# A change to a kernel

A Trainium2 kernel in Tile. Each change is traced through the code before it is run; then its result is given, and at the end why.

## The inputs

From the reference program:

~~~python
D_MODEL = 1024
BATCH = 1
SEQ = 256
DEPTH = 2
N_MIXERS = 2
MOBA_HEADS = 16
MOBA_HEAD_DIM = D_MODEL // MOBA_HEADS
MOBA_BLOCK = 256
MOBA_TOPK = 3
MOBA_QCHUNK = 128
GMLP_EXPAND = 6
GMLP_DV = GMLP_EXPAND * D_MODEL // 2
GMLP_GROUPS = 8
GMLP_GROUP_DIM = GMLP_DV // GMLP_GROUPS
GMLP_CHUNK = 128
MOE_GROUPS = 8
MOE_EXPERTS_PER_GROUP = 8
MOE_EXPERTS = MOE_GROUPS * MOE_EXPERTS_PER_GROUP
MOE_TOPK = 2
MOE_D_EXPERT = D_MODEL // 4
MOE_ROW_BLOCK = 128
LN_EPS = 1e-5
DEEPNORM_ALPHA = (2.0 * DEPTH) ** 0.25
DEEPNORM_BETA = (8.0 * DEPTH) ** -0.25
N_MOBA_LAYERS = (DEPTH + 1) // 2
N_GMLP_LAYERS = DEPTH // 2
kernel_name = "hybrid_moba_gmlp_hmoe_deepnorm"
_drawn_inputs = setup_inputs
def setup_inputs(seed: int = 0) -> dict:
    key = jax.random.key(seed)
    ks = jax.random.split(key, 24)
    D, E, F = D_MODEL, MOE_EXPERTS, MOE_D_EXPERT
    nrm = lambda k, shape, s: jax.random.normal(k, shape, jnp.float32) * s
    return {
        "x": nrm(ks[0], (BATCH, SEQ, D), 1.0),
        "moba_w_qkv": nrm(ks[1], (N_MOBA_LAYERS, D, 3 * D), D ** -0.5),
        "moba_w_o": nrm(ks[2], (N_MOBA_LAYERS, D, D), D ** -0.5 * DEEPNORM_BETA),
        "gmlp_w_in": nrm(ks[3], (N_GMLP_LAYERS, D, 2 * GMLP_DV), D ** -0.5),
        "gmlp_b_in": nrm(ks[4], (N_GMLP_LAYERS, 2 * GMLP_DV), 0.02),
        "gmlp_ln_g": 1.0 + nrm(ks[5], (N_GMLP_LAYERS, GMLP_DV), 0.02),
        "gmlp_ln_b": nrm(ks[6], (N_GMLP_LAYERS, GMLP_DV), 0.02),
        "gmlp_w_s": nrm(ks[7], (N_GMLP_LAYERS, GMLP_GROUPS, GMLP_CHUNK, GMLP_CHUNK), GMLP_CHUNK ** -0.5),
        "gmlp_b_s": 1.0 + nrm(ks[8], (N_GMLP_LAYERS, GMLP_GROUPS, GMLP_CHUNK), 0.02),
        "gmlp_w_out": nrm(ks[9], (N_GMLP_LAYERS, GMLP_DV, D), GMLP_DV ** -0.5 * DEEPNORM_BETA),
        "ln1_g": 1.0 + nrm(ks[10], (DEPTH, D), 0.02),
        "ln1_b": nrm(ks[11], (DEPTH, D), 0.02),
        "ln2_g": 1.0 + nrm(ks[12], (DEPTH, D), 0.02),
        "ln2_b": nrm(ks[13], (DEPTH, D), 0.02),
        "moe_w_grp": nrm(ks[14], (DEPTH, D, MOE_GROUPS), D ** -0.5),
        "moe_b_grp": nrm(ks[15], (DEPTH, MOE_GROUPS), 0.01),
        "moe_w_rt": nrm(ks[16], (DEPTH, D, E), D ** -0.5),
        "moe_b_rt": nrm(ks[17], (DEPTH, E), 0.01),
        "moe_w1": nrm(ks[18], (DEPTH, E, D, F), D ** -0.5),
        "moe_w3": nrm(ks[19], (DEPTH, E, D, F), D ** -0.5),
        "moe_w2": nrm(ks[20], (DEPTH, E, F, D), F ** -0.5 * DEEPNORM_BETA),
    }
def setup_inputs(seed=0):
    import zlib
    import numpy as np
    out = dict(_drawn_inputs(seed))
    spreads = {}
    factors = {'gmlp_b_in': 7.782,
     'gmlp_ln_g': 38.866,
     'gmlp_ln_b': 37.2,
     'gmlp_b_s': 28.008,
     'moe_b_grp': 27.353,
     'moe_b_rt': 23.525}
    for name, (base, spread) in spreads.items():
        noise = np.random.default_rng([zlib.crc32(name.encode()), seed]).standard_normal(out[name].shape)
        drawn = base * np.exp(spread * noise) if base else spread * noise
        out[name] = __import__('jax').numpy.asarray(drawn.astype(out[name].dtype))
    for name, factor in factors.items():
        out[name] = (out[name] * factor).astype(out[name].dtype)
    return out
~~~

## The kernel

This version passes the check below. Parts that the changes do not touch are left out, as marked.

~~~python
from contextlib import ExitStack
import concourse.bass as bass
import concourse.tile as tile
from concourse import mybir
from concourse._compat import with_exitstack
from concourse.masks import make_identity
F32 = mybir.dt.float32
BF16 = mybir.dt.bfloat16
I32 = mybir.dt.int32
AF = mybir.ActivationFunctionType
OP = mybir.AluOpType
AX = mybir.AxisListType
PSUM = bass.MemoryType.PSUM
SP = mybir.EngineType.SP
P = 128
D = 1024
T = 256
NT = T // P
KC = D // P
DEPTH = 2
HEADS = 16
DV = 3072
NCH = DV // P
GG = 8
# ... lines 25 to 45 stand in the diff
    psB = ctx.enter_context(tc.tile_pool(name="psB", bufs=2, space=PSUM))
# ... lines 47 to 55 stand in the diff
    flip = [0]
    def copy(o, i):
        flip[0] ^= 1
        if flip[0]:
# ... lines 60 to 70 stand in the diff
    nc.gpsimd.memset(maskc, 0.0)
# ... lines 72 to 169 stand in the diff
                        r = slice(64 * j, 64 * j + 64)
                        nc.tensor.matmul(ss[j][:, o:o + n], qT[r, c, q * P:(q + 1) * P], kT[r, c, :n],
                                         start=True, stop=True)
                po = bank(psY, "Y")
                pts = []
                for j in range(2):
                    p = att2.tile([P, 384], F32, tag="p", name="p")
                    m = att2.tile([P, 2], F32, tag="m", name="m")
                    nc.vector.tensor_add(p, ss[j][:, :384], maskc)
                    nc.vector.tensor_reduce(m[:, 0:1], p[:, :P], axis=AX.X, op=OP.max, negate=True)
                    nc.vector.tensor_reduce(m[:, 1:2], p[:, P:], axis=AX.X, op=OP.max, negate=True)
                    l = att2.tile([P, 2], F32, tag="l", name="l")
                    nc.scalar.activation(p[:, :P], p[:, :P], AF.Exp, bias=m[:, 0:1], accum_out=l[:, 0:1])
                    nc.scalar.activation(p[:, P:], p[:, P:], AF.Exp, bias=m[:, 1:2], accum_out=l[:, 1:2])
                    nc.vector.reciprocal(l, l)
                    nc.vector.tensor_scalar(p[:, :P], p[:, :P], l[:, 0:1], None, op0=OP.mult)
                    nc.vector.tensor_scalar(p[:, P:], p[:, P:], l[:, 1:2], None, op0=OP.mult)
                    pp = bank(psY, "Y")
                    for i in range(3):
                        nc.tensor.transpose(pp[:, i * P:(i + 1) * P], p[:, i * P:(i + 1) * P], ident)
                    pt = att2.tile([P, 384], F32, tag="pt", name="pt")
                    nc.scalar.copy(pt, pp[:, :384])
# ... lines 192 to 258 stand in the diff
                for j in range(2):
                    i = 2 * i2 + j
                    g = i // 3
                    pu = bank(psA, "A")
                    for kc in range(KC):
                        nc.tensor.matmul(pu[:, :T], w[:, kc, j * P:(j + 1) * P], xT[:, kc, :],
                                         start=(kc == 0), stop=(kc == KC - 1))
                    u = gm2.tile([P, T], F32, tag="u", name="u")
                    nc.scalar.activation(u, pu[:, :T], AF.Gelu, bias=cols[:, 0, i:i + 1])
                    cc = gm2.tile([P, P], F32, tag="cc", name="cc")
                    nc.vector.scalar_tensor_tensor(cc, rs[:, g, :], cols[:, 2, i:i + 1], bs[:, g, :],
# ... lines 270 to 299 stand in the diff
                nc.vector.tensor_add(lg[:, a, :], ps[:, :72], br)
            def bc(v, n):
                return v[:, :, None].to_broadcast([P, NT, n])
            def over(c, n):
# ... lines 304 to 309 stand in the diff
            def first_max(vals, m, rev, idx, n, name):
                tmp = new(n, name + "t")
                oh = new(n, name)
                nc.vector.tensor_tensor(tmp, vals, bc(m, n), op=OP.is_equal)
                nc.vector.tensor_mul(tmp, tmp, over(rev, n))
                nc.vector.tensor_reduce(idx, tmp, axis=AX.X, op=OP.max)
                nc.vector.tensor_tensor(oh, over(rev, n), bc(idx, n), op=OP.is_equal)
                return oh
            nc.vector.tensor_reduce(gm, gl, axis=AX.X, op=OP.max)
            dg = new(EG, "dg")
            nc.vector.tensor_tensor(dg, gl, bc(gm, EG), op=OP.subtract)
            nc.scalar.activation(dg, dg, AF.Exp)
            nc.vector.tensor_reduce(se, dg, axis=AX.X, op=OP.add)
            og = first_max(gl, gm, rev8, ig, EG, "og")
            pen = new(EG, "pen")
            nc.vector.tensor_scalar(pen, og, -1.0, -NEG, op0=OP.add, op1=OP.mult)
            em = new(NE, "em")
            for a in range(NT):
                em4 = em[:, a, :].rearrange("p (g e) -> p g e", g=EG)
                nc.vector.tensor_tensor(em4, el[:, a, :].rearrange("p (g e) -> p g e", g=EG),
                                        og[:, a, :, None].to_broadcast([P, EG, EG]), op=OP.mult)
                nc.vector.tensor_tensor(em4, em4, pen[:, a, :, None].to_broadcast([P, EG, EG]), op=OP.add)
            nc.vector.tensor_reduce(m1, em, axis=AX.X, op=OP.max)
            o1 = first_max(em, m1, rev64, i1, NE, "o1")
            em2 = new(NE, "em2")
            nc.vector.scalar_tensor_tensor(em2, o1, NEG, em, op0=OP.mult, op1=OP.add)
            nc.vector.tensor_reduce(m2, em2, axis=AX.X, op=OP.max)
            o2 = first_max(em2, m2, rev64, i2, NE, "o2")
            nc.vector.tensor_sub(e2, m2, m1)
            nc.scalar.activation(e2, e2, AF.Exp)
# ... lines 340 to 356 stand in the diff
            cnt, ex, base, end, p1, p2, nk = (q[:, i:i + 1] for i in range(7))
            nc.vector.tensor_copy(cnt, pc[:NE, 0:1])
            gt = mr.tile([NE, 8], F32, name="gt")
            nc.vector.tensor_scalar(gt, thr, cnt, None, op0=OP.is_lt)
            nc.vector.tensor_reduce(nk, gt, axis=AX.X, op=OP.add)
# ... lines 362 to 379 stand in the diff
            rank = new(NE, "rank")
            nc.vector.tensor_copy(rank, pr[:, :2 * NE].rearrange("p (a e) -> p a e", a=NT))
            sl = new(NE, "sl")
            nc.vector.scalar_tensor_tensor(sl, rank, float(CAP), over(d12[:, NE:], NE), op0=OP.is_lt, op1=OP.mult)
            nc.vector.tensor_add(sl, sl, over(d12[:, :NE], NE))
            nc.vector.tensor_add(sl, sl, rank)
            sm = []
            for oh, s in ((o1, s1), (o2, s2)):
                nc.vector.tensor_mul(oh, oh, sl)
                nc.vector.tensor_reduce(s, oh, axis=AX.X, op=OP.add)
                m = new(NBT, f"sm{len(sm)}")
                nc.vector.tensor_tensor(m, over(nib, NBT), bc(s, NBT), op=OP.add)
                sm.append(m)
# ... lines 393 to 431 stand in the diff
                        kc = 4 * k4 + k
                        for a in range(NT):
# ... lines 434 to 521 stand in the diff
        return np.ascontiguousarray(a)
    x = np.asarray(i["x"])[0]
    wqkv = np.asarray(i["moba_w_qkv"])[0]
    wo = np.asarray(i["moba_w_o"])[0]
    win = np.asarray(i["gmlp_w_in"])[0]
    wout = np.asarray(i["gmlp_w_out"])[0]
    bin_ = np.asarray(i["gmlp_b_in"])[0]
    w1, w3, w2 = (np.asarray(i[k]) for k in ("moe_w1", "moe_w3", "moe_w2"))
    o = {
        "x": c(x),
        "xT": c(x.T.reshape(KC, P, T).transpose(1, 0, 2)),
        "wqkv": c(wqkv.reshape(KC, P, 3, 4, 256).transpose(3, 2, 1, 0, 4)).reshape(12, P, 2048),
        "wo": c(wo.reshape(4, 2, P, D).transpose(0, 2, 1, 3)).reshape(4, P, 2048),
        "wu": c(win[:, :DV].reshape(KC, P, 12, 256).transpose(2, 1, 0, 3)).reshape(12, P, 2048),
        "wv": c(win[:, DV:].reshape(2, 4, P, 6, 512).transpose(3, 0, 2, 1, 4)).reshape(12, P, 2048),
        "wout": c(wout.reshape(12, 2, P, D).transpose(0, 2, 1, 3)).reshape(12, P, 2048),
        "gb_v": c(bin_[DV:]),
        "gcols": c(np.stack([bin_[:DV].reshape(NCH, P).T, np.asarray(i["gmlp_ln_g"])[0].reshape(NCH, P).T,
                             np.asarray(i["gmlp_ln_b"])[0].reshape(NCH, P).T], axis=1)),
        "gb_s": c(np.asarray(i["gmlp_b_s"])[0].reshape(GG * P)),
        "gw_s": c(np.asarray(i["gmlp_w_s"])[0].transpose(2, 0, 1)),
        "wr": c(np.concatenate([np.asarray(i["moe_w_grp"]), np.asarray(i["moe_w_rt"])], axis=2)
                .reshape(DEPTH, KC, P, 72).transpose(0, 2, 1, 3)),
        "br": c(np.concatenate([np.asarray(i["moe_b_grp"]), np.asarray(i["moe_b_rt"])], axis=1)),
        "w13": c(np.stack([w1.reshape(DEPTH, NE, 2, 4, P, 256), w3.reshape(DEPTH, NE, 2, 4, P, 256)], axis=5)
                 .transpose(0, 2, 1, 4, 3, 5, 6)).reshape(DEPTH, 2, NE, P, 2048),
        "w2": c(w2.reshape(DEPTH, NE, 2, P, D).transpose(0, 1, 3, 2, 4)).reshape(DEPTH, NE, P, 2048),
    }
    for k in ("ln1_g", "ln1_b", "ln2_g", "ln2_b"):
        o[k] = c(np.asarray(i[k]))
    return o
def kernel(**inputs):
# ... lines 554 to 557 left out
    t = {k: nc.dram_tensor(f"in_{k}", a.shape, mybir.dt.from_np(a.dtype), kind="ExternalInput").ap()
         for k, a in arrays.items()}
    out = nc.dram_tensor("out_0", (T, D), F32, kind="ExternalOutput").ap()
# ... lines 561 to 563 left out
    return r.results[0]["out_0"].reshape(1, T, D)
~~~

## The check

Each version is built for the chip and then run in the instruction-level simulator with its race detector on. The run must end, and the outputs must be finite and agree with the reference within bounds. A version can fail by a data race, a semaphore race, a deadlock, NaN or inf, wrong values, a read of memory that it has not written, or a refusal by the build. The simulator fills memory that was never written with NaN and refuses most reads of bytes that still belong to an earlier tile. Tile gives a tile its slot at its first write; tiles of one tag take their slots in the order in which the code first writes them, while other ready work may be reordered; a deadlock over slots is found when the kernel is built.

## Change 1, to the kernel above

~~~diff
--- before.py
+++ after.py
@@ -25,21 +25,23 @@
 NE = 64
 EG = 8
 CAP = 32
-NB = NE // 4
-NBT = 20
+ND = 1
+NMAIN = NE - ND
+NB = -(-NMAIN // 4)
+NTAIL = 4
+NBT = NB + NTAIL
 STAT = 8
+STARTS = [4 * b for b in range(NB)] + [NMAIN + 4 * b for b in range(NTAIL)]
 EPS = 1e-5
 ALPHA = (2.0 * DEPTH) ** 0.25
 SCALE = 64.0 ** -0.5
 NEG = -3.0e38
-RING = 14
+RING = 23
+LATE = 4
 @with_exitstack
 def trunk(ctx: ExitStack, tc: tile.TileContext, t, out):
     nc = tc.nc
     const = ctx.enter_context(tc.tile_pool(name="const", bufs=1))
-    xs = ctx.enter_context(tc.tile_pool(name="xs", bufs=2))
-    xtp = ctx.enter_context(tc.tile_pool(name="xtp", bufs=1))
-    lnp = ctx.enter_context(tc.tile_pool(name="lnp", bufs=1))
     small = ctx.enter_context(tc.tile_pool(name="small", bufs=2))
     ring = ctx.enter_context(tc.tile_pool(name="ring", bufs=RING))
     psA = ctx.enter_context(tc.tile_pool(name="psA", bufs=2, space=PSUM))
@@ -47,9 +49,13 @@
     psY = ctx.enter_context(tc.tile_pool(name="psY", bufs=4, space=PSUM))
     def bank(pool, tag):
         return pool.tile([P, 512], F32, tag=tag, name=tag)
-    def piece(src):
-        w = ring.tile([P, 2048], F32, tag="w", name="w")
-        nc.sync.dma_start(w, src)
+    def slot():
+        return ring.tile([P, 2048], F32, tag="w", name="w")
+    def piece(src, parts=1):
+        w = slot()
+        n = 2048 // parts
+        for i in range(parts):
+            nc.sync.dma_start(w[:, i * n:(i + 1) * n], src[:, i * n:(i + 1) * n])
         return w
     def row_bc(src, n):
         return bass.AP(tensor=src.tensor, offset=src.offset, ap=[[0, P], [1, n]])
@@ -60,11 +66,13 @@
             nc.vector.tensor_copy(o, i)
         else:
             nc.scalar.copy(o, i)
-    xT = xtp.tile([P, KC, T], F32, tag="xT", name="xT")
-    nc.sync.dma_start(xT, t["xT"])
-    qkv_w = [piece(t["wqkv"][i]) for i in range(3)]
-    x = xs.tile([P, NT, D], F32, tag="x", name="x")
-    nc.scalar.dma_start(x, t["x"].rearrange("(a p) d -> p a d", p=P))
+    xT = slot().rearrange("p (k t) -> p k t", k=KC)
+    wq = slot()
+    for i in range(4):
+        nc.sync.dma_start(xT[:, 2 * i:2 * i + 2, :], t["xT"][:, 2 * i:2 * i + 2, :])
+        nc.sync.dma_start(wq[:, i * 512:(i + 1) * 512], t["wqkv"][0][:, i * 512:(i + 1) * 512])
+    qkv_w = [wq] + [piece(t["wqkv"][i]) for i in range(1, 3)]
+    x = slot().rearrange("p (a d) -> p a d", a=NT)
     ident = const.tile([P, P], F32, name="ident")
     make_identity(nc, ident)
     maskc = const.tile([P, 384], F32, name="maskc")
@@ -72,98 +80,105 @@
     for c0 in (0, 256):
         nc.gpsimd.affine_select(out=maskc[:, c0:c0 + P], in_=maskc[:, c0:c0 + P], compare_op=OP.is_ge,
                                 fill=NEG, base=0, pattern=[[-1, P]], channel_multiplier=1)
-    triu = const.tile([P, P], F32, name="triu")
-    nc.gpsimd.memset(triu, 1.0)
-    nc.gpsimd.affine_select(out=triu, in_=triu, compare_op=OP.is_gt, fill=0.0, base=0,
+    triu_b = const.tile([P, P], BF16, name="triu_b")
+    nc.gpsimd.memset(triu_b, 1.0)
+    nc.gpsimd.affine_select(out=triu_b, in_=triu_b, compare_op=OP.is_gt, fill=0.0, base=0,
                             pattern=[[1, P]], channel_multiplier=-1)
-    triu_b = const.tile([P, P], BF16, name="triu_b")
-    nc.gpsimd.tensor_copy(triu_b, triu)
     ones = const.tile([P, P], F32, name="ones")
     nc.gpsimd.memset(ones, 1.0)
     ones_b = const.tile([P, P], BF16, name="ones_b")
     nc.gpsimd.memset(ones_b, 1.0)
     mhalf = const.tile([P, 1], F32, name="mhalf")
     nc.gpsimd.memset(mhalf, -0.5)
-    def iota(shape, pattern, base, mult, name):
+    def iota(out, pattern, base, mult):
+        nc.gpsimd.iota(out, pattern=pattern, base=base, channel_multiplier=mult,
+                       allow_small_or_imprecise_dtypes=True)
+    def ramp(shape, pattern, base, mult, name):
         it = const.tile(shape, F32, name=name)
-        nc.gpsimd.iota(it, pattern=pattern, base=base, channel_multiplier=mult,
-                       allow_small_or_imprecise_dtypes=True)
+        iota(it, pattern, base, mult)
         return it
-    iota_t = iota([P, T], [[1, T]], 0, 0, "iota_t")
-    rev8 = iota([P, EG], [[-1, EG]], EG, 0, "rev8")
-    rev64 = iota([P, NE], [[-1, NE]], NE, 0, "rev64")
-    nib = iota([P, NBT], [[-P, NBT]], 0, 0, "nib")
-    tokid = iota([P, NT], [[P, NT]], 0, 1, "tokid")
-    eidx = iota([NE, 1], [[0, 1]], 0, 1, "eidx")
-    thr = iota([NE, 8], [[CAP, 8]], 0, 0, "thr")
-    iota80 = iota([NE, 4 * NBT], [[1, 4 * NBT]], 0, 0, "iota80")
+    iota_t = ramp([P, T], [[1, T]], 0, 0, "iota_t")
+    rev8 = ramp([P, EG], [[-1, EG]], EG, 0, "rev8")
+    rev64 = ramp([P, NE], [[-1, NE]], NE, 0, "rev64")
+    nib = const.tile([P, NBT], F32, name="nib")
+    iota(nib[:, :NB], [[-P, NB]], 0, 0)
+    iota(nib[:, NB:], [[-P, NTAIL]], -CAP * NMAIN, 0)
+    tokid = ramp([P, NT], [[P, NT]], 0, 1, "tokid")
+    eidx = ramp([NE, 1], [[0, 1]], 0, 1, "eidx")
+    eblk = ramp([NE, 1], [[0, 1]], 1 - ND, 1, "eblk")
+    thr = ramp([NE, 8], [[CAP, 8]], 0, 0, "thr")
+    iota80 = ramp([NE, 4 * NBT], [[1, 4 * NBT]], 0, 0, "iota80")
+    dense = const.tile([NE, 1], F32, name="dense")
+    nc.vector.tensor_scalar(dense, eidx, float(ND), 1.0e4, op0=OP.is_lt, op1=OP.mult)
     stat = const.tile([NE, 1], F32, name="stat")
-    nc.vector.tensor_scalar(stat, eidx, float(STAT), None, op0=OP.is_lt)
+    nc.vector.tensor_scalar(stat, eidx, float(ND), None, op0=OP.is_ge)
+    nc.vector.scalar_tensor_tensor(stat, eidx, float(ND + STAT), stat, op0=OP.is_lt, op1=OP.mult)
+    statd = const.tile([NE, 1], F32, name="statd")
+    nc.vector.tensor_add(statd, stat, dense)
+    nc.vector.tensor_scalar(thr, thr, dense, None, op0=OP.add)
     def load_ln(g, b, l):
-        gb = lnp.tile([P, D], F32, tag="g", name="g")
-        bb = lnp.tile([P, D], F32, tag="b", name="b")
-        nc.scalar.dma_start(gb, row_bc(t[g][l], D))
-        nc.scalar.dma_start(bb, row_bc(t[b][l], D))
-        return gb, bb
-    def layer_norm(s, gb, bb):
-        g, b = gb, bb
-        st = small.tile([P, 2, 6], F32, tag="bns", name="bns")
-        for h in range(2):
-            nc.vector.bn_stats(st[:, h, :], s[:, h * 512:(h + 1) * 512])
-        mv = small.tile([P, 2], F32, tag="mv", name="mv")
-        nc.vector.bn_aggr(mv, st)
-        rstd = rsqrt(mv[:, 1:2])
-        nc.vector.scalar_tensor_tensor(s, s, mv[:, 0:1], g, op0=OP.subtract, op1=OP.mult)
-        nc.vector.scalar_tensor_tensor(s, s, rstd, b, op0=OP.mult, op1=OP.add)
+        gb = slot()
+        nc.sync.dma_start(gb[:, :D], row_bc(t[g][l], D))
+        nc.sync.dma_start(gb[:, D:], row_bc(t[b][l], D))
+        return gb
     def rsqrt(var):
         ve = small.tile([P, 1], F32, tag="ve", name="ve")
         nc.vector.tensor_scalar(ve, var, EPS, None, op0=OP.add)
         r = small.tile([P, 1], F32, tag="rs", name="rs")
         nc.gpsimd.tensor_tensor(r, ve, mhalf, op=OP.pow)
         return r
-    def residual(x, acc):
-        s = xs.tile([P, NT, D], F32, tag="x", name="s")
-        for a in range(NT):
-            for h in range(2):
-                nc.vector.scalar_tensor_tensor(s[:, a, h * 512:(h + 1) * 512], x[:, a, h * 512:(h + 1) * 512],
-                                               ALPHA, acc[a][h], op0=OP.mult, op1=OP.add)
-        return s
-    def transposed(x):
-        xT = xtp.tile([P, KC, T], F32, tag="xT", name="xT")
-        for a in range(NT):
-            for k4 in range(2):
-                ps = bank(psB, "B")
-                for k in range(4):
-                    kc = 4 * k4 + k
-                    nc.tensor.transpose(ps[:, k * P:(k + 1) * P], x[:, a, kc * P:(kc + 1) * P], ident)
-                copy(xT[:, 4 * k4:4 * k4 + 4, a * P:(a + 1) * P], ps.rearrange("p (k t) -> p k t", k=4))
-        return xT
+    def close(x, a, acc, gb, then):
+        st = small.tile([P, 2, 6], F32, tag="bns", name="bns")
+        for h in range(2):
+            s = x[:, a, h * 512:(h + 1) * 512]
+            nc.vector.scalar_tensor_tensor(s, s, ALPHA, acc[a][h], op0=OP.mult, op1=OP.add)
+            nc.vector.bn_stats(st[:, h, :], s)
+        mv = small.tile([P, 2], F32, tag="mv", name="mv")
+        nc.vector.bn_aggr(mv, st)
+        rstd = rsqrt(mv[:, 1:2])
+        for h in range(2):
+            sl = slice(h * 512, (h + 1) * 512)
+            s = x[:, a, sl]
+            nc.vector.scalar_tensor_tensor(s, s, mv[:, 0:1], gb[:, sl], op0=OP.subtract, op1=OP.mult)
+            nc.vector.scalar_tensor_tensor(s, s, rstd, gb[:, D + h * 512:D + (h + 1) * 512], op0=OP.mult, op1=OP.add)
+            then(a, h)
+    def transposer(x):
+        xT = slot().rearrange("p (k t) -> p k t", k=KC)
+        def half(a, h):
+            ps = bank(psB, "B")
+            for k in range(4):
+                kc = 4 * h + k
+                nc.tensor.transpose(ps[:, k * P:(k + 1) * P], x[:, a, kc * P:(kc + 1) * P], ident)
+            nc.scalar.copy(xT[:, 4 * h:4 * h + 4, a * P:(a + 1) * P], ps.rearrange("p (k t) -> p k t", k=4))
+        return xT, half
     def attention(xT, x):
-        with tc.tile_pool(name="att", bufs=1) as att, tc.tile_pool(name="att2", bufs=2) as att2:
-            qT = att.tile([P, KC, T], F32, name="qT")
-            kT = att.tile([P, KC, T], F32, name="kT")
-            v = att.tile([P, NT, D], F32, name="v")
-            oT = att.tile([P, KC, T], F32, name="oT")
+        with tc.tile_pool(name="att2", bufs=2) as att2:
+            oT = slot().rearrange("p (c t) -> p c t", c=KC)
             def qkv(g, w):
-                for dst, scale in ((qT, SCALE), (kT, 1.0)):
-                    wt = w[0 if dst is qT else 1].rearrange("p (k f) -> p k f", k=KC)
+                y = slot()
+                qT = y[:, 0:512].rearrange("p (c t) -> p c t", c=2)
+                kT = y[:, 512:1024].rearrange("p (c t) -> p c t", c=2)
+                v = y[:, 1024:1536].rearrange("p (a f) -> p a f", a=NT)
+                for i, dst in ((0, qT), (1, kT)):
+                    wt = w[i].rearrange("p (k f) -> p k f", k=KC)
                     for c in range(2):
                         ps = bank(psA, "A")
                         for kc in range(KC):
                             nc.tensor.matmul(ps[:, :T], wt[:, kc, c * P:(c + 1) * P], xT[:, kc, :],
                                              start=(kc == 0), stop=(kc == KC - 1))
-                        if dst is qT:
-                            nc.scalar.mul(dst[:, 2 * g + c, :], ps[:, :T], scale)
+                        if i == 0:
+                            nc.scalar.mul(dst[:, c, :], ps[:, :T], SCALE)
                         else:
-                            nc.vector.tensor_copy(dst[:, 2 * g + c, :], ps[:, :T])
+                            nc.vector.tensor_copy(dst[:, c, :], ps[:, :T])
                 wt = w[2].rearrange("p (k f) -> p k f", k=KC)
                 for a in range(NT):
                     ps = bank(psA, "A")
                     for kc in range(KC):
                         nc.tensor.matmul(ps[:, :256], xT[:, kc, a * P:(a + 1) * P], wt[:, kc, :],
                                          start=(kc == 0), stop=(kc == KC - 1))
-                    nc.scalar.copy(v[:, a, g * 256:(g + 1) * 256], ps[:, :256])
-            def heads(c):
+                    nc.scalar.copy(v[:, a, :], ps[:, :256])
+                return qT, kT, v
+            def heads(g, c, qT, kT, v):
                 ss = [bank(psB, "B") for _ in range(2)]
                 for q, n, o in ((0, P, 0), (1, T, P)):
                     for j in range(2):
@@ -192,67 +207,87 @@
                     pts.append(pt)
                 for n0, a in ((0, 0), (P, 1)):
                     for j in range(2):
-                        h = 2 * c + j
+                        f = 128 * c + 64 * j
                         rhs = pts[j][:, :T] if a == 0 else pts[j][:, T:]
-                        nc.tensor.matmul(po[64 * j:64 * j + 64, n0:T], v[:, a, h * 64:h * 64 + 64], rhs,
+                        nc.tensor.matmul(po[64 * j:64 * j + 64, n0:T], v[:, a, f:f + 64], rhs,
                                          start=(a == 0), stop=(a == 1))
-                nc.vector.tensor_copy(oT[:, c, :], po[:, :T])
+                nc.vector.tensor_copy(oT[:, 2 * g + c, :], po[:, :T])
             w = qkv_w
-            wo = []
             for g in range(4):
-                qkv(g, w)
+                y = qkv(g, w)
+                if g == 0:
+                    nc.sync.dma_start(x, t["x"].rearrange("(a p) d -> p a d", p=P))
                 if g < 3:
                     w = [piece(t["wqkv"][3 * (g + 1) + i]) for i in range(3)]
-                heads(2 * g)
-                heads(2 * g + 1)
+                for c in range(2):
+                    heads(g, c, *y)
             wo = [piece(t["wo"][i]).rearrange("p (c n) -> p c n", c=2) for i in range(4)]
+            gb = load_ln("ln1_g", "ln1_b", 0)
+            yT, half = transposer(x)
             acc = [[bank(psY, "Y") for _ in range(2)] for _ in range(NT)]
-            for a in range(NT):
-                for c in range(KC):
-                    for h in range(2):
-                        nc.tensor.matmul(acc[a][h], oT[:, c, a * P:(a + 1) * P],
-                                         wo[c // 2][:, c % 2, h * 512:(h + 1) * 512],
-                                         start=(c == 0), stop=(c == KC - 1))
-            return residual(x, acc)
+            def proj(a, h, cs):
+                for c in cs:
+                    nc.tensor.matmul(acc[a][h], oT[:, c, a * P:(a + 1) * P],
+                                     wo[c // 2][:, c % 2, h * 512:(h + 1) * 512],
+                                     start=(c == 0), stop=(c == KC - 1))
+            proj(0, 0, range(KC))
+            proj(0, 1, range(KC))
+            proj(1, 0, range(KC))
+            close(x, 0, acc, gb, half)
+            proj(1, 1, range(KC))
+            close(x, 1, acc, gb, half)
+            return yT
     def gmlp(xT, x):
         with tc.tile_pool(name="gm", bufs=1) as gm, tc.tile_pool(name="gm2", bufs=2) as gm2:
-            bv = gm.tile([P, DV], F32, name="bv")
-            nc.scalar.dma_start(bv, row_bc(t["gb_v"], DV))
             cols = gm.tile([P, 3, NCH], F32, name="cols")
             nc.scalar.dma_start(cols, t["gcols"])
-            bs = gm.tile([P, GG, P], F32, name="bs")
+            wb = slot().rearrange("p (i g q) -> p i g q", i=2, g=GG)
+            ws, bs = wb[:, 0], wb[:, 1]
+            nc.scalar.dma_start(ws, t["gw_s"])
             nc.scalar.dma_start(bs, row_bc(t["gb_s"], GG * P).rearrange("p (g q) -> p g q", g=GG))
-            ws = gm.tile([P, GG, P], F32, name="ws")
-            nc.scalar.dma_start(ws, t["gw_s"])
             nc.gpsimd.affine_select(out=ws, in_=ws, compare_op=OP.is_ge, fill=0.0, base=0,
                                     pattern=[[0, GG], [1, P]], channel_multiplier=-1)
             rs = gm.tile([P, GG, P], F32, name="rs")
-            for h in range(2):
-                ps = bank(psA, "A")
-                nc.tensor.matmul(ps, ones, ws[:, 4 * h:4 * h + 4, :], start=True, stop=True)
-                nc.scalar.copy(rs[:, 4 * h:4 * h + 4, :], ps.rearrange("p (g q) -> p g q", g=4))
-            v = [gm.tile([P, DV], F32, name=f"v{a}") for a in range(NT)]
+            vt = [slot().rearrange("p (a f) -> p a f", a=NT) for _ in range(3)]
             st = gm.tile([P, NT, 6, 6], F32, name="vst")
-            for cb in range(6):
+            def v_part(cb, w, a, bv):
+                ps = bank(psA, "A") if a == 0 else bank(psB, "B")
+                for kc in range(KC):
+                    nc.tensor.matmul(ps, xT[:, kc, a * P:(a + 1) * P], w[kc // 4][:, kc % 4, :],
+                                     start=(kc == 0), stop=(kc == KC - 1))
+                v = vt[cb // 2][:, a, (cb % 2) * 512:(cb % 2) * 512 + 512]
+                nc.vector.tensor_add(v, ps, bv)
+                nc.scalar.activation(v, v, AF.Gelu)
+                nc.vector.bn_stats(st[:, a, cb, :], v)
+            def v_load(cb):
                 w = [piece(t["wv"][2 * cb + i]).rearrange("p (k f) -> p k f", k=4) for i in range(2)]
-                ps = [bank(psA, "A") for _ in range(NT)]
-                for kc in range(KC):
-                    for a in range(NT):
-                        nc.tensor.matmul(ps[a], xT[:, kc, a * P:(a + 1) * P], w[kc // 4][:, kc % 4, :],
-                                         start=(kc == 0), stop=(kc == KC - 1))
-                sl = slice(cb * 512, (cb + 1) * 512)
-                for a in range(NT):
-                    nc.vector.tensor_add(v[a][:, sl], ps[a], bv[:, sl])
-                    nc.scalar.activation(v[a][:, sl], v[a][:, sl], AF.Gelu)
-                    nc.vector.bn_stats(st[:, a, cb, :], v[a][:, sl])
+                bv = gm2.tile([P, 512], F32, tag="bv", name="bv")
+                nc.scalar.dma_start(bv, row_bc(t["gb_v"][cb * 512:(cb + 1) * 512], 512))
+                return w, bv
+            for c2 in range(3):
+                ld = [v_load(2 * c2 + i) for i in range(2)]
+                for a, i in ((0, 0), (0, 1), (1, 0), (1, 1)):
+                    v_part(2 * c2 + i, ld[i][0], a, ld[i][1])
+                if c2 == 0:
+                    for h in range(2):
+                        ps = bank(psA, "A")
+                        nc.tensor.matmul(ps, ones, ws[:, 4 * h:4 * h + 4, :], start=True, stop=True)
+                        nc.scalar.copy(rs[:, 4 * h:4 * h + 4, :], ps.rearrange("p (g q) -> p g q", g=4))
+            nrm = []
             for a in range(NT):
                 mv = small.tile([P, 2], F32, tag="mv", name="mv")
                 nc.vector.bn_aggr(mv, st[:, a])
-                r = rsqrt(mv[:, 1:2])
-                for q in range(4):
-                    sl = slice(q * 768, (q + 1) * 768)
-                    nc.vector.tensor_scalar(v[a][:, sl], v[a][:, sl], mv[:, 0:1], r, op0=OP.subtract, op1=OP.mult)
+                nrm.append((mv, rsqrt(mv[:, 1:2])))
+            for cb in range(6):
+                for a in range(NT):
+                    v = vt[cb // 2][:, a, (cb % 2) * 512:(cb % 2) * 512 + 512]
+                    nc.vector.tensor_scalar(v, v, nrm[a][0][:, 0:1], nrm[a][1], op0=OP.subtract, op1=OP.mult)
             acc = [[bank(psY, "Y") for _ in range(2)] for _ in range(NT)]
+            def proj(a, i, mx, wo):
+                for h in range(2):
+                    nc.tensor.matmul(acc[a][h], mx[:, a, :], wo[:, i % 2, h * 512:(h + 1) * 512],
+                                     start=(i == 0), stop=(i == NCH - 1))
+            late = []
             for i2 in range(NCH // 2):
                 w = piece(t["wu"][i2]).rearrange("p (k f) -> p k f", k=KC)
                 wo = piece(t["wout"][i2]).rearrange("p (c n) -> p c n", c=2)
@@ -270,30 +305,38 @@
                                                    op0=OP.mult, op1=OP.add)
                     pm = bank(psB, "B")
                     for a in range(NT):
-                        nc.tensor.matmul(pm[:, a * P:(a + 1) * P], v[a][:, i * P:(i + 1) * P], ws[:, g, :],
-                                         start=True, stop=True)
-                    mx = gm2.tile([P, NT, P], F32, tag="mx", name="mx")
+                        nc.tensor.matmul(pm[:, a * P:(a + 1) * P], vt[i // 8][:, a, (i % 8) * P:(i % 8 + 1) * P],
+                                         ws[:, g, :], start=True, stop=True)
+                    mx = gm2.tile([P, NT, P], F32, tag="mx", name="mx", bufs=LATE + 1)
                     nc.vector.scalar_tensor_tensor(mx, pm[:, :T].rearrange("p (a q) -> p a q", a=NT),
                                                    cols[:, 1, i:i + 1],
                                                    cc[:, None, :].to_broadcast([P, NT, P]),
                                                    op0=OP.mult, op1=OP.add)
                     nc.vector.tensor_mul(mx, mx, u.rearrange("p (a q) -> p a q", a=NT))
-                    for a in range(NT):
-                        for h in range(2):
-                            nc.tensor.matmul(acc[a][h], mx[:, a, :], wo[:, j, h * 512:(h + 1) * 512],
-                                             start=(i == 0), stop=(i == NCH - 1))
-            return residual(x, acc)
-    def moe(l, x):
-        gb, bb = load_ln("ln2_g", "ln2_b", l)
-        with tc.tile_pool(name="mr", bufs=1) as mr, tc.tile_pool(name="mo", bufs=2) as mo:
+                    if i < NCH - LATE:
+                        for a in range(NT):
+                            proj(a, i, mx, wo)
+                    else:
+                        late.append((i, mx, wo))
+            gb = load_ln("ln1_g", "ln1_b", 1)
+            yT, half = transposer(x)
+            for l in late:
+                proj(0, *l)
+            for l in late[:-1]:
+                proj(1, *l)
+            close(x, 0, acc, gb, half)
+            proj(1, *late[-1])
+            close(x, 1, acc, gb, half)
+            return yT
+    def moe(l, xT, x, then):
+        with tc.tile_pool(name="mr", bufs=1) as mr:
             wr = mr.tile([P, KC, 72], F32, name="wr")
             nc.scalar.dma_start(wr, t["wr"][l])
             br = mr.tile([P, 72], F32, name="br")
             nc.scalar.dma_start(br, row_bc(t["br"][l], 72))
-            xT = transposed(x)
             lg = mr.tile([P, NT, 72], F32, name="lg")
             for a in range(NT):
-                ps = bank(psA, "A")
+                ps = bank(psB, "B")
                 for kc in range(KC):
                     nc.tensor.matmul(ps[:, :72], xT[:, kc, a * P:(a + 1) * P], wr[:, kc, :],
                                      start=(kc == 0), stop=(kc == KC - 1))
@@ -304,6 +347,36 @@
                 return c[:, None, :].to_broadcast([P, NT, n])
             def new(n, name, dt=F32):
                 return mr.tile([P, NT, n], dt, name=name)
+            def dense_up(e):
+                w = [piece(t["w13"][l, half, e]).rearrange("p (k f) -> p k f", k=4) for half in range(2)]
+                pa = [bank(psA, "A") for _ in range(NT)]
+                for half in range(2):
+                    for k in range(4):
+                        kc = 4 * half + k
+                        for a in range(NT):
+                            nc.tensor.matmul(pa[a], xT[:, kc, a * P:(a + 1) * P], w[half][:, k, :],
+                                             start=(kc == 0), stop=(kc == KC - 1))
+                h = new(256, f"dh{e % 2}")
+                for a in range(NT):
+                    nc.scalar.activation(h[:, a, :], pa[a][:, :256], AF.Silu)
+                    nc.vector.tensor_mul(h[:, a, :], h[:, a, :], pa[a][:, 256:])
+                return h
+            def dense_down(e, h, gate, acc):
+                w2 = piece(t["w2"][l, e]).rearrange("p (c n) -> p c n", c=2)
+                pt = bank(psA, "A")
+                for a in range(NT):
+                    nc.vector.tensor_scalar(h[:, a, :], h[:, a, :], gate[:, a:a + 1], None, op0=OP.mult)
+                    for c in range(2):
+                        nc.tensor.transpose(pt[:, (2 * c + a) * P:(2 * c + a + 1) * P],
+                                            h[:, a, c * P:(c + 1) * P], ident)
+                hT = mr.tile([P, 2, T], F32, tag="dT", name="dT")
+                nc.scalar.copy(hT, pt.rearrange("p (c s) -> p c s", c=2))
+                for a in range(NT):
+                    for n in range(2):
+                        for c in range(2):
+                            nc.tensor.matmul(acc[a][n], hT[:, c, a * P:(a + 1) * P], w2[:, c, n * 512:(n + 1) * 512],
+                                             start=(e == 0 and c == 0), stop=False)
+            dh = [dense_up(e) for e in range(ND)]
             gl, el = lg[:, :, :EG], lg[:, :, EG:]
             r = mr.tile([P, 12, NT], F32, name="r")
             gm, se, ig, m1, i1, m2, i2, e2, g1, g2, s1, s2 = (r[:, i, :] for i in range(12))
@@ -340,17 +413,22 @@
             nc.vector.scalar_tensor_tensor(g1, e2, 1.0, se, op0=OP.add, op1=OP.mult)
             nc.vector.reciprocal(g1, g1)
             nc.vector.tensor_mul(g2, e2, g1)
+            dgate = new(ND, "dgate")
+            dg2 = new(ND, "dg2")
+            nc.vector.tensor_tensor(dgate, o1[:, :, :ND], bc(g1, ND), op=OP.mult)
+            nc.vector.tensor_tensor(dg2, o2[:, :, :ND], bc(g2, ND), op=OP.mult)
+            nc.vector.tensor_add(dgate, dgate, dg2)
             v1, v2 = new(2, "v1"), new(2, "v2")
             for v, g in ((v1, g1), (v2, g2)):
                 nc.vector.tensor_copy(v[:, :, 0], tokid)
                 nc.vector.tensor_copy(v[:, :, 1], g)
             ab = new(NE, "ab", BF16)
             nc.vector.tensor_add(ab, o1, o2)
-            pr = bank(psA, "A")
+            pr = bank(psB, "B")
             nc.tensor.matmul(pr[:, 0:NE], triu_b, ab[:, 0, :], start=True, stop=True)
             nc.tensor.matmul(pr[:, NE:2 * NE], ones_b, ab[:, 0, :], start=True, stop=False)
             nc.tensor.matmul(pr[:, NE:2 * NE], triu_b, ab[:, 1, :], start=False, stop=True)
-            pc = bank(psA, "A")
+            pc = bank(psB, "B")
             for a in range(NT):
                 nc.tensor.matmul(pc[:NE, 0:1], ab[:, a, :], ones_b[:, 0:1], start=(a == 0), stop=(a == NT - 1))
             q = mr.tile([NE, 8], F32, name="q")
@@ -362,18 +440,17 @@
             nc.vector.tensor_scalar(ex, nk, stat, stat, op0=OP.max, op1=OP.subtract)
             exb = mr.tile([NE, 1], BF16, name="exb")
             nc.vector.tensor_copy(exb, ex)
-            pb = bank(psA, "A")
+            pb = bank(psB, "B")
             nc.tensor.matmul(pb[:NE, 0:1], triu_b[:NE, :NE], exb, start=True, stop=True)
             nc.vector.tensor_scalar(base, pb[:NE, 0:1], float(STAT), None, op0=OP.add)
             nc.vector.tensor_add(end, base, ex)
-            nc.vector.tensor_scalar(p1, base, stat, float(CAP), op0=OP.subtract, op1=OP.mult)
-            nc.vector.tensor_sub(p2, eidx, base)
-            nc.vector.tensor_scalar(p2, p2, 1.0, float(CAP), op0=OP.add, op1=OP.mult)
-            nc.vector.tensor_mul(p2, p2, stat)
+            nc.vector.tensor_scalar(p1, base, statd, float(CAP), op0=OP.subtract, op1=OP.mult)
+            nc.vector.tensor_sub(p2, eblk, base)
+            nc.vector.tensor_scalar(p2, p2, stat, float(CAP), op0=OP.mult, op1=OP.mult)
             dd = mr.tile([NE, 2 * NE], F32, name="dd")
             nc.vector.tensor_scalar(dd[:, :NE], ident[:NE, :NE], p1, None, op0=OP.mult)
             nc.vector.tensor_scalar(dd[:, NE:], ident[:NE, :NE], p2, None, op0=OP.mult)
-            pd = bank(psA, "A")
+            pd = bank(psB, "B")
             nc.tensor.matmul(pd[:, :2 * NE], ones[:NE, :], dd, start=True, stop=True)
             d12 = mr.tile([P, 2 * NE], F32, name="d12")
             nc.scalar.copy(d12, pd[:, :2 * NE])
@@ -393,39 +470,39 @@
             mb = mr.tile([NE, 4 * NBT], F32, name="mb")
             nc.vector.tensor_scalar(mb, iota80, base, None, op0=OP.is_ge)
             nc.vector.scalar_tensor_tensor(mb, iota80, end, mb, op0=OP.is_lt, op1=OP.mult)
-            pl = bank(psA, "A")
+            pl = bank(psB, "B")
             nc.tensor.matmul(pl[0:1, 0:4 * NBT], eidx, mb, start=True, stop=True)
             nc.tensor.matmul(pl[0:1, 4 * NBT:4 * NBT + 1], exb, ones_b[:NE, 0:1], start=True, stop=True,
                              skip_group_check=True)
             li = mr.tile([1, 4 * NBT + 1], I32, name="li")
             nc.vector.tensor_copy(li, pl[0:1, 0:4 * NBT + 1])
-            def load13(b, half, regs):
-                ws = []
-                for j in range(4):
-                    w = ring.tile([P, 2048], F32, tag="w", name="w")
-                    e = regs[j]
-                    nc.sync.dma_start(w, t["w13"][l, half, bass.ds(e, 1)])
-                    ws.append(w.rearrange("p (k f) -> p k f", k=4))
-                return ws
+            def load13(half, regs):
+                return [piece_at(t["w13"][l, half], e).rearrange("p (k f) -> p k f", k=4) for e in regs]
             def load2(regs):
-                ws = []
-                for j in range(4):
-                    w = ring.tile([P, 2048], F32, tag="w", name="w")
-                    nc.sync.dma_start(w, t["w2"][l, bass.ds(regs[j], 1)])
-                    ws.append(w.rearrange("p (c n) -> p c n", c=2))
-                return ws
+                return [piece_at(t["w2"][l], e).rearrange("p (c n) -> p c n", c=2) for e in regs]
+            def piece_at(src, e):
+                w = slot()
+                nc.sync.dma_start(w, src[bass.ds(e, 1)])
+                return w
             def block_regs(b):
-                if 4 * b + 3 < STAT:
-                    return [4 * b + j for j in range(4)]
-                return [nc.values_load(li[0:1, 4 * b + j:4 * b + j + 1], engines=(SP,), min_val=0, max_val=NE - 1)
-                        for j in range(4)]
+                n = NMAIN - STARTS[b] if b == NB - 1 else 4
+                s0 = STARTS[b]
+                if s0 + n <= STAT:
+                    return [ND + s0 + j for j in range(n)]
+                return [nc.values_load(li[0:1, s0 + j:s0 + j + 1], engines=(SP,), min_val=0, max_val=NE - 1)
+                        for j in range(n)]
             def gather(b):
-                oh = [mo.tile([P, NT, P], F32, tag=f"oh{i}", name=f"oh{i}") for i in range(3)]
+                m = slot()
+                oh = [m[:, 256 * i:256 * i + 256].rearrange("p (a s) -> p a s", a=NT) for i in range(3)]
+                n = CAP * (NMAIN - STARTS[b]) if b == NB - 1 else P
                 for i in range(2):
-                    nc.vector.tensor_tensor(oh[i], over(iota_t[:, :P], P),
-                                            sm[i][:, :, b:b + 1].to_broadcast([P, NT, P]), op=OP.is_equal)
+                    if n < P:
+                        nc.vector.memset(oh[i][:, :, n:], 0.0)
+                    nc.vector.tensor_tensor(oh[i][:, :, :n], over(iota_t[:, :n], n),
+                                            sm[i][:, :, b:b + 1].to_broadcast([P, NT, n]), op=OP.is_equal)
                 nc.gpsimd.tensor_tensor(oh[2], oh[0], oh[1], op=OP.add)
-                xg = mo.tile([P, KC, P], F32, tag="xg", name="xg")
+                y = slot()
+                xg = y[:, :D].rearrange("p (k s) -> p k s", k=KC)
                 for k4 in range(2):
                     ps = bank(psB, "B")
                     for k in range(4):
@@ -434,88 +511,78 @@
                             nc.tensor.matmul(ps[:, k * P:(k + 1) * P], x[:, a, kc * P:(kc + 1) * P], oh[2][:, a, :],
                                              start=(a == 0), stop=(a == NT - 1))
                     copy(xg[:, 4 * k4:4 * k4 + 4, :], ps.rearrange("p (k s) -> p k s", k=4))
-                pi = bank(psA, "A")
+                pi = bank(psB, "B")
                 for i, v in ((0, v1), (1, v2)):
                     for a in range(NT):
                         nc.tensor.matmul(pi[:, 0:2], oh[i][:, a, :], v[:, a, :],
                                          start=(i == 0 and a == 0), stop=(i == 1 and a == NT - 1))
-                info = mo.tile([P, 2], F32, tag="info", name="info")
+                info = small.tile([P, 2], F32, tag="info", name="info")
                 nc.vector.tensor_copy(info, pi[:, 0:2])
-                gT = mo.tile([P, T], F32, tag="gT", name="gT")
+                gT = m[:, 768:1024]
                 nc.vector.tensor_scalar(gT, iota_t, info[:, 0:1], info[:, 1:2], op0=OP.is_equal, op1=OP.mult)
-                return xg, gT
-            def up(b, xg, regs):
+                return xg, gT, m[:, 1024:1280], m[:, 1280:1536].rearrange("p (c s) -> p c s", c=2), y[:, D:]
+            def up(xg, h, regs):
                 pa = bank(psA, "A")
                 for half in range(2):
-                    w = load13(b, half, regs)
+                    w = load13(half, regs)
                     for k in range(4):
                         kc = 4 * half + k
                         for j in range(4):
-                            nc.tensor.matmul(pa[32 * j:32 * j + 32, :], xg[:, kc, 32 * j:32 * j + 32], w[j][:, k, :],
+                            nc.tensor.matmul(pa[32 * j:32 * j + 32, :], xg[:, kc, 32 * j:32 * j + 32],
+                                             w[min(j, len(w) - 1)][:, k, :],
                                              start=(kc == 0), stop=(kc == KC - 1))
-                h = mo.tile([P, 256], F32, tag="h", name="h")
                 nc.scalar.activation(h, pa[:, :256], AF.Silu)
                 nc.vector.tensor_mul(h, h, pa[:, 256:])
-                return h
-            def down(h, w):
+            def down(h, hT, ye, w):
                 pt = bank(psA, "A")
                 for c in range(2):
                     nc.tensor.transpose(pt[:, c * P:(c + 1) * P], h[:, c * P:(c + 1) * P], ident)
-                hT = mo.tile([P, 2, P], F32, tag="hT", name="hT")
                 nc.vector.tensor_copy(hT, pt[:, :256].rearrange("p (c s) -> p c s", c=2))
-                ye = mo.tile([P, D], F32, tag="ye", name="ye")
                 for n in range(2):
                     py = bank(psB, "B")
                     for c in range(2):
                         for j in range(4):
                             nc.tensor.matmul(py[32 * j:32 * j + 32, :], hT[:, c, 32 * j:32 * j + 32],
-                                             w[j][:, c, n * 512:(n + 1) * 512], start=(c == 0), stop=(c == 1))
+                                             w[min(j, len(w) - 1)][:, c, n * 512:(n + 1) * 512],
+                                             start=(c == 0), stop=(c == 1))
                     copy(ye[:, n * 512:(n + 1) * 512], py)
-                return ye
+            def combine(b, gT, ye):
+                for a in range(NT):
+                    for n in range(2):
+                        nc.tensor.matmul(acc[a][n], gT[:, a * P:(a + 1) * P], ye[:, n * 512:(n + 1) * 512],
+                                         start=False, stop=(b == NB - 1), skip_group_check=(b >= NB))
             acc = [[bank(psY, "Y") for _ in range(2)] for _ in range(NT)]
             nxt = gather(0)
+            for e in range(ND):
+                dense_down(e, dh[e], dgate[:, :, e], acc)
             for b in range(NB):
-                xg, gT = nxt
+                xg, gT, h, hT, ye = nxt
                 regs = block_regs(b)
-                h = up(b, xg, regs)
+                up(xg, h, regs)
                 w2 = load2(regs)
                 if b + 1 < NB:
                     nxt = gather(b + 1)
-                ye = down(h, w2)
-                for a in range(NT):
-                    for n in range(2):
-                        nc.tensor.matmul(acc[a][n], gT[:, a * P:(a + 1) * P], ye[:, n * 512:(n + 1) * 512],
-                                         start=(b == 0), stop=(b == NB - 1))
-            s = residual(x, acc)
+                down(h, hT, ye, w2)
+                combine(b, gT, ye)
+            gb = load_ln("ln2_g", "ln2_b", l)
             more = nc.values_load(li[0:1, 4 * NBT:4 * NBT + 1], min_val=0, max_val=4 * NBT)
-            with tc.If(more > NE - STAT):
+            with tc.If(more > NMAIN - STAT):
                 for b in range(NB, NBT):
-                    xg, gT = gather(b)
+                    xg, gT, h, hT, ye = gather(b)
                     regs = block_regs(b)
-                    h = up(b, xg, regs)
-                    ye = down(h, load2(regs))
-                    for a in range(NT):
-                        for n in range(2):
-                            py = bank(psY, "Y")
-                            nc.tensor.matmul(py, gT[:, a * P:(a + 1) * P], ye[:, n * 512:(n + 1) * 512],
-                                             start=True, stop=True)
-                            sa = s[:, a, n * 512:(n + 1) * 512]
-                            nc.vector.tensor_add(sa, sa, py)
+                    up(xg, h, regs)
+                    down(h, hT, ye, load2(regs))
+                    combine(b, gT, ye)
             for a in range(NT):
-                layer_norm(s[:, a, :], gb, bb)
-            return s
-    gb, bb = load_ln("ln1_g", "ln1_b", 0)
-    s = attention(xT, x)
-    for a in range(NT):
-        layer_norm(s[:, a, :], gb, bb)
-    x = moe(0, s)
-    gb, bb = load_ln("ln1_g", "ln1_b", 1)
-    s = gmlp(transposed(x), x)
-    for a in range(NT):
-        layer_norm(s[:, a, :], gb, bb)
-    x = moe(1, s)
-    for a in range(NT):
-        nc.sync.dma_start(out[a * P:(a + 1) * P, :], x[:, a, :])
+                close(x, a, acc, gb, then)
+    def store(a, h):
+        sl = slice(h * 512, (h + 1) * 512)
+        nc.sync.dma_start(out[a * P:(a + 1) * P, sl], x[:, a, sl])
+    xT = attention(xT, x)
+    yT, half = transposer(x)
+    moe(0, xT, x, half)
+    xT = gmlp(yT, x)
+    moe(1, xT, x, store)
 def _laid_out(i):
     import numpy as np
     def c(a):
~~~

### Trace

1. Hunks in order.
- Constants: ND=1, NMAIN=63, NB=16, NTAIL=4, NBT=20, STARTS = 0,4,…,60,63,67,71,75; RING 14→23; LATE=4; pools xs, xtp, lnp removed.
- `slot()` and `piece(parts)` draw from ring tag "w".
- xT, wq, x become ring slots; the load of x moves into `attention`.
- Constants: triu_b built in bf16, nib split, eblk, dense, stat, statd, thr shifted.
- `close` works in place on x; `transposer` writes a ring slot.
- Attention: oT and per-group y in ring slots; projection interleaved with `close`.
- gMLP: wb, vt in ring; bv per chunk; mx bufs=5; four late chunks.
- MoE: router banks move to psB; dense expert 0; gather buffers in ring; tail accumulates into acc inside `tc.If`.
- Top level: new call order, `store` per half.

2. SBUF per partition. Ring: 23 × 8192 = 188416 B. Const at 32 B padding: ident 512, maskc 1536, triu_b 256, ones 512, ones_b 256, mhalf 32, iota_t 1024, rev8 32, rev64 256, nib 96, tokid 32, eidx 32, eblk 32, thr 32, iota80 320, dense/stat/statd 96: 5056. Small, 2 bufs: bns 64, mv, ve, rs, info 32 each: 384. Base 193856.
- Attention: att2 = 2 × (1536+1536+32+32) = 6272, total 200128.
- gMLP: cols 288, rs 4096, vst 288, bv 4096, u 2048, cc 1024, mx 5×1024 = 5120: 16960, total 210816.
- MoE mr: wr 2304, br 288, lg 576, dh0 2048, dT 2048, r 96, dg/ogt/og/pen 256, em/o1t/o1/em2/o2t/o2 3072, dgate/dg2/v1/v2 128, ab 256, q/gt/exb 96, dd and d12 1024, rank and sl 1024, sm 320, mb 320, li 352: 14208, total 208064.
The Trainium skill, "SBUF — State Buffer", gives about 208 KiB (212992 B) after the 16 KiB scratch. The gMLP peak has 2176 B to spare; the figure is approximate, so the margin is thin.

3. Ring slots: can first writes exceed 23 live tiles? x is first written at `if g == 0: nc.sync.dma_start(x, …)`, after qkv(0) and before any `close` reads it; it holds one slot throughout. Attention end: x, oT, four wo, gb, yT, xT, a few y: under 15. gMLP late: x, xT, wb, three vt, two late wo, two wu, gb, yT: 12. MoE block b: x, m and y for two blocks, four w13, four w13, four w2: 17, each w13 group freed by its own matmuls. Prefetch slots come later in write order than what frees them. moe(0)'s yT is first written in the final `close`. In the If body the outside tiles are x and gb; one tail block needs 14. All counts stay below 23.

4. PSUM: psA 2, psB 2, psY 4 banks. Attention acc takes four Y after the last po is copied. `close(x, 0, …)` reads acc[0][h] while `proj(1, 1, …)` writes a different tile and bank. `half` uses B only. In MoE, `dense_up` holds both A until Silu and `tensor_mul` read them, which need no router result. Router banks lg, pr, pc, pb, pd, pl cycle on B. pr is held until `tensor_copy(rank, pr…)`, written after pc, pb, pd. Does that cycle? pr takes slot 0, pc slot 1; pc is freed by `tensor_copy(cnt, …)`, pb by `base`, pd by `nc.scalar.copy(d12, …)`; one slot suffices for that chain. `gather`: ps, ps, pi each copied out at once.

5. Attention indices. `heads(g, c)`: qT[r, c, …] with c in 0..1 matches the [P,2,256] view. v column f = 128c+64j covers 0,64,128,192 within group g, head 4g+2c+j. oT index 2g+c runs 0..7. y columns 1536.. are never read.

6. `close`: s = ALPHA·x + acc, stats per half, then (s−mean)·g, ·rstd + b, with b at gb[:, D+…]. Same arithmetic as the removed code. After attention x holds LN1 and yT its transpose; moe(0) writes LN2 through `half` into the second yT, which gmlp reads as xT. Chain consistent.

7. gMLP. vt[cb//2][:, a, (cb%2)·512…]: chunk i covers columns 128i, tile i//8, offset (i%8)·128; i=23 gives tile 2, 896..1024. Late i=20..23 keep four mx plus a fifth slot; no further mx follows. wo[:, i%2] equals j. start at i=0, stop at i=23 per bank. rs is written at c2==0, before `cc` reads it. The per-tile `bufs=` argument is a new use; its acceptance is not shown by printed lines.

8. Routing. stat = 1 for e in 1..8; statd = 1e4 for e=0. thr[0] ≥ 1e4 > 256, so nk=0 and ex=0 for expert 0. base = 8 + prefix. Expert 0: p1 = (8−1e4)·32, p2=0, slot about −3.2e5, matching no iota value. eblk = e (base 1−ND = 0). Static e, rank<32: 32(base−1) + 32(e−base) + rank = 32(e−1)+rank, subslot e−1; `block_regs` gives ND+s0+j = subslot+1. Rank ≥ 32: 32(base−1)+rank, rank 32 lands at subslot base. Dynamic e: 32·base+rank. Matches mb.

9. Block 15: n=3 registers li[60..62]; gather n=96, columns 96..127 zeroed by memset, so oh is fully written. xg columns 96.. are 0, h=0, gT rows 96.. carry gate 0; `w[min(j, 2)]` is in range. Tail: nib = −2016−128k, STARTS 63+4k, 32·63 = 2016; last li index 78 < 80. The total sits at li[80]. Used subslots = 8+more; tail needed when above 63, i.e. more > 55, as written. Capacity: sum of ex ≤ 55 + 16 = 71 would give 79 subslots, indices to 78.

10. Dense expert. pt layout (2c+a)·128 matches hT[c, a·128+s]. dgate is zero for tokens not routed to 0. `dense_down` opens each acc bank with start at c==0; `combine` adds with start=False. The Trainium skill, "PSUM — Partial Sum Buffer", says last_mm leaves written bits set, so tail matmuls after the stop still accumulate; no start touches those Y banks between. `skip_group_check=(b >= NB)` covers the group check on those matmuls. Whether a later read check or the If handles outer PSUM tiles differently lies outside the printed lines.

11. New operands. GpSimd: affine_select on bf16 SBUF triu_b, iota into nib slices, add on oh slices: no PSUM. `tensor_mul(h, h, pa[a][:, 256:])` has one PSUM input. `tensor_scalar(p2, p2, stat, CAP)` uses an fp32 pointer scalar on 64 partitions from 0. In-place `stat` and `thr` updates are exact overlaps. `store` writes disjoint halves of out, covering all four.

12. Weighing. No certain fault emerged. Remaining risks, in order met: SBUF refusal at the 210816 B gMLP peak or over `bufs=`; a slot deadlock around the If; accumulation into stopped acc groups. The riskiest new access is the tail `combine`, closed by `skip_group_check=(b >= NB)` and the start in `dense_down`. The version is expected to pass.

Verdict before the run: it passes the check (chance of passing: 66 in 100).

### Result

The version deadlocked.

~~~text
DeadlockException: Deadlock detected!
Tile w_3542 (needed by I-3541, BassTileConditionalBlock from kernel.py::569) is waiting for a slot of tag 'w' (without tag= or offset=, a tile's tag is its name) of pool 'ring' (bufs=23); only 2 of that tag's slots are held (by w_3524, w_87), but this control-flow block can't start until as many are free as its body uses.
If the tiles on a line above must be live at the same time, raise bufs= for their tag or give some of them another tag.
  line 628, in kernel: with tile.TileContext(nc) as tc:
~~~

## Trying a fix

The message says that the `tc.If` block needs slots of tag `w` while w_3524 and w_87 hold two of 23. The tail body calls `gather`, `load13` twice and `load2` four times: 2 + 8 + 4 = 14 tiles each, 56 in all. The block likely claims all 23 slots at its start, since 21 free do not suffice. By first use, the holders are likely `x`, kept for the whole kernel, and `gb`, loaded just before the block; `close` reads both after it. The change set this off by drawing `gb` from `slot()` above the If. One repair is to leave no ring tile live across the block, in either `moe` call. `x` takes its own tile, paid for by one ring slot; a separate `gb` buffer would exceed SBUF, so its load moves below the body.

~~~diff
--- before.py
+++ after.py
@@ -37,5 +37,5 @@
 SCALE = 64.0 ** -0.5
 NEG = -3.0e38
-RING = 23
+RING = 22
 LATE = 4
 @with_exitstack
@@ -73,5 +73,5 @@
         nc.sync.dma_start(wq[:, i * 512:(i + 1) * 512], t["wqkv"][0][:, i * 512:(i + 1) * 512])
     qkv_w = [wq] + [piece(t["wqkv"][i]) for i in range(1, 3)]
-    x = slot().rearrange("p (a d) -> p a d", a=NT)
+    x = const.tile([P, NT, D], F32, name="x")
     ident = const.tile([P, P], F32, name="ident")
     make_identity(nc, ident)
@@ -565,5 +565,4 @@
                 down(h, hT, ye, w2)
                 combine(b, gT, ye)
-            gb = load_ln("ln2_g", "ln2_b", l)
             more = nc.values_load(li[0:1, 4 * NBT:4 * NBT + 1], min_val=0, max_val=4 * NBT)
             with tc.If(more > NMAIN - STAT):
@@ -574,4 +573,5 @@
                     down(h, hT, ye, load2(regs))
                     combine(b, gT, ye)
+            gb = load_ln("ln2_g", "ln2_b", l)
             for a in range(NT):
                 close(x, a, acc, gb, then)
~~~

With `x` in `const` and `gb` first written after the body, all 22 ring slots can drain before the block, and later tiles of the tag wait behind it in write order. The total stays at 210816 B, since 8192 B moves from ring to const, and the other phases keep the 22 slots they had beside `x`. What remains is whatever the deadlock hid: the tail accumulation into `acc` inside the If, and values not yet compared. Chance of passing: 83 in 100.

The patched version passed the check.

The run confirms that the block fits once `x` leaves tag `w` and `gb`, which still draws from that tag, is first written after the block; it was not on a chip. It tested both moves together, so neither is proven alone. The patch cures the fault for the check, giving up a ring slot and the early `gb` load. Two slips: "`load2` four times" is one call per tail block, drawing four tiles; "a separate `gb` buffer would exceed SBUF" holds only if the ring stays at 22.

## Why change 1 failed

The rule that decides the case is in the message: a control-flow block "can't start until as many are free as its body uses". Tiles of the body's tag that are read after the block by work that depends on it, as `close` does through `acc`, can never be released before it.

The kernel before the change drew 48 ring tiles in that body with `RING = 14`, so the demand is likely capped at `bufs`. Its `s` and `gb` lived in `xs` and `lnp`, which left the ring free at entry.

On a chip. The build stops while the instructions are being ordered, so no program exists and nothing reaches a chip.

The trace in hindsight. Step 3 went wrong: "In the If body the outside tiles are x and gb; one tail block needs 14. All counts stay below 23." It counted one trip of `for b in range(NB, NBT)` instead of four.

The printed diff showed the new condition: with `xs` and `lnp` removed, tiles living across the `If` shared tag "w" with the body's tiles. Step 1 recorded the removal, and step 3 did not ask what those pools had kept free.

Step 12 listed "a slot deadlock around the If" without a mechanism, then named the tail `combine` as the riskiest access. The patched version keeps that `combine`, `bufs=LATE + 1` and the 210816 B gMLP total of step 2, and passed, so none of these was a fault for the check.

To carry over. When a change moves long-lived tiles into a pool tag that a `tc.If` body also allocates from, count every tile of that tag over the whole unrolled body, take that count as at most `bufs`, and, to be safe, compare it with `bufs` minus the slots held across the block. A body that draws more tiles than `bufs` can still be built, as the 48 tiles with 14 slots and the 56 with 22 show, but then the safe course is to hold no slot of the tag across the block. A per-trip peak does not answer that question.
